# A change to a kernel

A Trainium2 kernel in Tile for eight cores. Each change is traced through the code before it is run; then its result is given, and at the end why.

## The inputs

From the reference program:

~~~python
D_MODEL = 1024
BATCH = 1
SEQ = 512
DEPTH = 2
GRID_W = 64
CTX_LEN = 256
N_EVEN = (DEPTH + 1) // 2
N_ODD = DEPTH // 2
EPS = 1e-6
CHUNK = 128
D_A = D_MODEL
A_GROUPS = 8
A_GROUP_DIM = D_A // A_GROUPS
D_B = D_MODEL
HYENA_ORDER = 2
SHORT_CONV = 3
FILTER_EMB = 33
FILTER_BANDS = (FILTER_EMB - 1) // 2
FILTER_HIDDEN = 64
DECAY_TARGET = 1e-2
FAST_DECAY_PCT = 0.3
SLOW_DECAY_PCT = 1.5
MIN_DECAY = math.log(DECAY_TARGET) / SLOW_DECAY_PCT
MAX_DECAY = math.log(DECAY_TARGET) / FAST_DECAY_PCT
D_IN_EVEN = 2 * D_A + (HYENA_ORDER + 1) * D_B
HEAD_DIM = 128
N_HEADS = D_MODEL // HEAD_DIM
N_KV_HEADS = 2
GQA_GROUP = N_HEADS // N_KV_HEADS
Q_BLOCK = 128
ROPE_THETA = 10000.0
D_QKV = (N_HEADS + 2 * N_KV_HEADS) * HEAD_DIM
D_FF = ((8 * D_MODEL + 3 * 256 - 1) // (3 * 256)) * 256
kernel_name = 'hybrid_gmlp_hyena_gqa_prefix_dit'
_first_inputs = setup_float32
_narrow_inputs = setup_float32
~~~

The reference program's inputs, by name, type and shape, before any split over the cores:

~~~text
x: bfloat16 [1, 512, 1024]
c: bfloat16 [1, 1024]
ctx: bfloat16 [1, 256, 1024]
c_ctx: bfloat16 [1024]
mod_w: bfloat16 [2, 1024, 6144]
mod_b: bfloat16 [2, 6144]
norm1_g: bfloat16 [2, 1024]
norm2_g: bfloat16 [2, 1024]
ffn_w_gu: bfloat16 [2, 1024, 5632]
ffn_w_down: bfloat16 [2, 2816, 1024]
even_w_in: bfloat16 [1, 1024, 5120]
gmlp_ln_g: bfloat16 [1, 1024]
gmlp_ln_b: bfloat16 [1, 1024]
gmlp_w_s: bfloat16 [1, 8, 128, 128]
gmlp_b_s: bfloat16 [1, 8, 128]
hyena_conv_w: bfloat16 [1, 3, 3072]
hyena_conv_b: bfloat16 [1, 3072]
hyena_f_w1: bfloat16 [1, 33, 64]
hyena_f_b1: bfloat16 [1, 64]
hyena_f_w2: bfloat16 [1, 64, 64]
hyena_f_b2: bfloat16 [1, 64]
hyena_f_w3: bfloat16 [1, 64, 4096]
hyena_freq: bfloat16 [1, 2, 64]
hyena_skip: bfloat16 [1, 2, 1024]
even_w_out: bfloat16 [1, 2048, 1024]
attn_w_qkv: bfloat16 [1, 1024, 1536]
attn_q_g: bfloat16 [1, 128]
attn_k_g: bfloat16 [1, 128]
attn_w_o: bfloat16 [1, 1024, 1024]
final_g: bfloat16 [1024]
~~~

## The kernel

This version passes the check below. Parts that the changes do not touch are left out, as marked.

~~~python
import contextlib
import math
import numpy as np
import concourse.bass as bass
from concourse import mybir
from concourse.replica_groups import get_cc_xor_peer_info
from concourse.libnrt import PhysicalAddress, get_dma_mask_from_physical, logical_to_physical_core_id
F32 = mybir.dt.float32
BF16 = mybir.dt.bfloat16
F16 = mybir.dt.float16
I32 = mybir.dt.int32
ACTF = mybir.ActivationFunctionType
OP = mybir.AluOpType
AX = mybir.AxisListType
ALL = ("core_a", "core_b", "hbm")
GROUPS = [list(range(8))]
NL, NCX = 512, 256
NT = NL + NCX
FF = 2816
FH = FF // 2
NM = FH // 128
# ... lines 22 to 29 stand in the diff
        "gmlp_b_s": (None, ALL, None),
        "hyena_skip": (None, None, ALL),
        "ffn_w_down": (None, "hbm", None),
    }
def _tables():
    t = np.arange(512, dtype=np.float64)
# ... lines 36 to 49 left out
    dft = np.concatenate([kt(cos), kt(sin), kt(sf), kt(cf), si, sic], axis=1).astype(np.float16)
# ... lines 51 to 62 left out
    zf = np.concatenate([z1, z2, z3], axis=1)
# ... lines 64 to 67 left out
    dec = np.exp(-tl[:, None] * deltas[None, :])
    dec = dec.reshape(6, 128, 8, 128).transpose(2, 1, 0, 3).reshape(8, 128, 768).astype(np.float16)
# ... lines 70 to 79 left out
    ident = np.eye(128)
# ... lines 81 to 83 left out
def kernel(tc, ins, outs):
    nc = tc.nc
    dft_np, zf_np, dec_np, rope_np, misc_np = _tables()
    dft_d = nc.inline_tensor(dft_np, name="dftc")
    zf_d = nc.inline_tensor(zf_np, name="zfeat")
# ... lines 89 to 91 left out
    V, S, G, T, SP = nc.vector, nc.scalar, nc.gpsimd, nc.tensor, nc.sync
    with contextlib.ExitStack() as st:
        wp = st.enter_context(tc.sbuf_pool(name="wts", bufs=1))
        hys = st.enter_context(contextlib.ExitStack())
        hx = hys.enter_context(tc.sbuf_pool(name="hx", bufs=1))
        hy = hys.enter_context(tc.sbuf_pool(name="hy", bufs=1))
        tp = hys.enter_context(tc.sbuf_pool(name="tmp", bufs=1))
        ps = st.enter_context(tc.psum_pool(name="ps", bufs=1))
        def ptile(shape, dt, tag, bufs=None, name=None):
            return ps.tile(shape, dt, tag=tag, bufs=bufs, name=name or tag)
        def mmp(shape, dt=F32, name="mmp"):
            return ptile(shape, dt, "mm", 5, name)
        def tpp(shape, dt=BF16, name="tpp"):
            return ptile(shape, dt, "tp", 2, name)
        def smp(shape, dt=F32, name="smp"):
            return ptile(shape, dt, "sm", 1, name)
        def after(dma, event):
            info = mybir.DependencyInfo(mybir.DependencyClass.Sync, mybir.DependencyReason.DATA)
            tc.add_manual_dep(dma.ins, event.ins.name, info, reason="load window")
        def ld(event, out, in_):
            d = SP.dma_start(out=out, in_=in_)
            if event is not None:
                after(d, event)
        pid = SP.partition_id()
        misc = wp.tile([128, 384], F16, name="misc")
        Rc = wp.tile([16, 128], BF16, name="Rc")
        Rv1 = wp.tile([28, 128], BF16, name="Rv1")
        Rv2 = wp.tile([42, 128], BF16, name="Rv2")
# ... lines 120 to 150 stand in the diff
                in_=ins["hyena_f_w3"].rearrange("o h (a c) -> (o h) a c", a=4)[:, :, bass.ds(pid * 128, 128)],
            )
        SP.dma_start(
# ... lines 154 to 168 stand in the diff
        ldrow("sk", 2, ins["hyena_skip"][0])
        ldrow("lng", 1, ins["gmlp_ln_g"][:, :])
        ldrow("lnb", 1, ins["gmlp_ln_b"][:, :])
        ldrow("n2", 16, ins["norm2_g"].rearrange("l (k p) -> (l k) p", p=128))
        ldrow("fg", 8, ins["final_g"].rearrange("(k p) -> k p", p=128))
# ... lines 174 to 183 stand in the diff
        Sf = dft[:, 4096:5120].rearrange("p (k f) -> p k f", k=4)
        Cf = dft[:, 5120:6144].rearrange("p (k f) -> p k f", k=4)
        Si = dft[:, 6144:6656]
        Sic = dft[:, 6656:6912]
        wsn = hy.tile([128, 128], BF16, name="wsn")
        bsb = hy.tile([128, 128], BF16, name="bsb")
        guv = ins["ffn_w_gu"].rearrange("l (k p) (g f) -> l p k g f", p=128, g=2)
        hb_id = pid % 2
        def load_gu(l, g, t, event, h0=0, h1=4):
            for h in range(h0, h1):
                ld(event, t[:, 2 * h : 2 * h + 2], guv[l, :, 2 * h : 2 * h + 2, g, bass.ds(hb_id * FH, FH)])
# ... lines 195 to 201 stand in the diff
        V.tensor_copy(identb[:], ident)
        onesb = wp.tile([128, 128], BF16, name="onesb")
        V.memset(onesb[:], 1.0)
        onesf = wp.tile([128, 128], F32, name="onesf")
        V.memset(onesf[:], 1.0)
        epsc = wp.tile([128, 1], F32, name="epsc")
        V.memset(epsc[:], 1e-6)
        exb = wp.tile([128, 1], F32, name="exb")
        V.memset(exb[:], -20 * math.log(2.0))
# ... lines 211 to 275 stand in the diff
            T.matmul(sp_[:], lhsT=onesf[:], rhs=ab[:], start=True, stop=True)
            sinv = wp.tile([128, 2], F32, name=f"sinv{l}{which}")
            V.tensor_scalar(sinv[:], sp_[:], 1.0 / 1024.0, 1e-30, OP.mult, OP.max)
            ss = wp.tile([128, 2], F32, name=f"ss{l}{which}")
            V.reciprocal(ss[:], sinv[:])
            gv = gg[:].rearrange("p a k c -> p (a k) c")
# ... lines 282 to 453 stand in the diff
            for ti, tab in enumerate((Ct, St)):
                p = mmp([128, 4, 128], name="zp")
                for j in range(nj):
                    for t in range(nj):
                        w = ctab(tab, g, t, 128 * j, 128)
                        if ti == 1 and j == 0:
# ... lines 460 to 471 left out
            y = tp.tile([128, 2, 4, 128], BF16, tag="yy", bufs=2, name="yy")
            V.tensor_tensor(y[:, 0, 0:nj], pc[:, 0, 0:nj], pq[:, 0, 0:nj], OP.subtract)
            V.tensor_tensor(y[:, 1, 0:nj], pc[:, 1, 0:nj], pq[:, 1, 0:nj], OP.add)
            return y
        def itab(ti, g, j, lo, n):
            if ti == 1 and j == 0:
# ... lines 478 to 484 stand in the diff
        r1T = totok(r116, 2)
        z1T = hy.tile([128, 6, 128], BF16, name="z1T")
        g1T = hy.tile([128, 6, 128], BF16, name="g1T")
        for g in range(2):
            nj = NJ[g]
            y = spectrum(vbT, g, 0)
            p = mmp([128, 4, 128], name="yp")
            for t in range(nj):
                for i in range(2 * nj):
                    ti, j = divmod(i, nj)
                    T.matmul(p[:, t], lhsT=itab(ti, g, j, 128 * t, 128), rhs=y[:, ti, j], start=(i == 0), stop=(i == 2 * nj - 1))
            sl = slice(TOFF[g], TOFF[g] + nj)
# ... lines 497 to 528 left out
        for g, (a, b) in enumerate(SEG):
            n = b - a
            nj = NJ[g]
# ... lines 532 to 544 left out
        with tc.collective(replica_groups=GROUPS, shared_outs=[yall[:]], sems=2) as cc:
            inc = cc.remote_dma_broadcast_einops(yall[:, 0], ybuf[:, 0], remote_sem=cc.sems[0], rearrange="R p S f -> S p R f")
# ... lines 547 to 550 left out
            for g, (a, b) in enumerate(SEG):
                nj = NJ[g]
                n = b - a
                y = spectrum(z1T, g, 1)
                p = mmp([128, 512], name="y2p")
                for i in range(2 * nj):
# ... lines 557 to 563 stand in the diff
                    ybuf[:, 1, :, o0:o1],
                    tz[:, 0:n].rearrange("p (s t) -> p s t", s=8),
                    r2[:, a:b].rearrange("p (s t) -> p s t", s=8),
                    OP.add,
                )
# ... lines 569 to 579 stand in the diff
        tp = st.enter_context(tc.sbuf_pool(name="tmp2", bufs=2, reuse_waits="tile"))
# ... lines 581 to 587 stand in the diff
        wo = at.tile([128, 8, 1024], BF16, name="wo")
        SEGS = ((0, 64, 0), (64, 96, 1))
        class Norm:
            def __init__(self, l, which, segs):
                self.segs, self.w = segs, segs[-1][1]
# ... lines 593 to 611 left out
            def finish(self, dst, nextf):
                rs, w = self.rstd(), self.w
                warm(nextf, rs[0:1, 0:1])
                for eng, k0, k1 in ((V, 0, 4), (G, 4, 8)):
                    n = k1 - k0
                    eng.tensor_tensor(
                        self.xg[:, k0:k1, 0:w], self.xg[:, k0:k1, 0:w], rs[:, 0:w].unsqueeze(1).to_broadcast([128, n, w]), OP.mult
                    )
                    for a, b, c in self.segs:
                        eng.tensor_tensor(
                            dst[:, k0:k1, a:b], self.xg[:, k0:k1, a:b], self.sh[:, k0:k1, c : c + 1].to_broadcast([128, n, b - a]), OP.add
# ... lines 623 to 629 stand in the diff
            p = mmp([128, 96], name="op")
            for i in range(16):
                a, r = divmod(i, 8)
                T.matmul(p[:], lhsT=wout[:, a * 8 + r, 128 * m : 128 * m + 128], rhs=yall[:, a, r], start=(i == 0), stop=(i == 15))
            ev = gated_add(p, m, 0, 16, SEGS)
# ... lines 635 to 639 left out
        def root_of(arm):
            dst = logical_to_physical_core_id(arm.logical - arm.logical % 8, arm.node_id_4)
            return PhysicalAddress.from_phys(dst, node_id=arm.node_id_4), get_dma_mask_from_physical(int(arm) % 128, dst)
        def pair_send(cc, arm, dst, src, sem):
            peer = get_cc_xor_peer_info(arm.logical, 1, node_id_4=arm.node_id_4)
            cc.remote_dma(
                dst, src, remote_sem=sem, pid=peer.peer_pid, routing_id=peer.peer_routing_id, dma_engine_mask=peer.peer_dma_mask
            )
            return bin(peer.peer_dma_mask).count("1")
        def ffn(l, segs, norm, after_add, hook):
# ... lines 650 to 653 left out
            with tc.collective(replica_groups=GROUPS, shared_outs=[h2[:, 1]], sems=1, alternate_barrier_sems=True) as cc:
                for arm in tc.SwitchCoreId([mybir.EngineType.Pool], n=128):
                    n = pair_send(cc, arm, h2[:, 1], h2[:, 0], cc.sems[0])
                cc.wait_inc(cc.sems[0], n, acquire=[h2[:, 1]])
# ... lines 658 to 677 left out
            pb = at.tile([128, 8, w], BF16, tag="pb", name=f"pb{l}")
            rb = at.tile([128, 8, w], BF16, tag="rb", name=f"rb{l}")
            with tc.collective(replica_groups=GROUPS, shared_outs=[rb[:]], sems=2, alternate_barrier_sems=True) as cc:
                for m in range(8):
                    p = mmp([128, 2, w], name="dnp")
# ... lines 683 to 689 stand in the diff
                        n = pair_send(cc, arm, rb[:, 4 * h : 4 * h + 4], pb[:, 4 * h : 4 * h + 4], cc.sems[h])
                for h in range(2):
                    cc.wait_inc(cc.sems[h], n, acquire=[rb[:, 4 * h : 4 * h + 4]])
            for h in range(2):
                e = V.tensor_tensor(xT[:, 4 * h : 4 * h + 4, 0:w], xT[:, 4 * h : 4 * h + 4, 0:w], rb[:, 4 * h : 4 * h + 4], OP.add)
                after_add(4 * h, 4 * h + 4)
            return e
# ... lines 697 to 708 stand in the diff
                wov_ = ins["attn_w_o"].rearrange("o (k p) n -> p (o k) n", p=128)
                ld(ev, wo[:, 0:4], wov_[:, 0:4])
                ld(ev, wo[:, 4:8], wov_[:, 4:8])
            if mt == NM - 1:
                gate.append(wp.tile([128, 8, FH], BF16, tag="gu0", name="gate1"))
# ... lines 714 to 719 left out
        ev = ffn(0, SEGS, norm, feed1, hook0)
# ... lines 721 to 789 left out
        with tc.collective(replica_groups=GROUPS, shared_outs=[kall[:], vall[:]], sems=2) as cc:
            i1 = cc.remote_dma_broadcast_einops(vall[:], vsb[:], remote_sem=cc.sems[1], repeat="R p f -> S p R f")
            qk_norm_rope(kp, 2, 96, 1, kf, "k")
            i0 = cc.remote_dma_broadcast_einops(kall[:], kf[:].rearrange("p a t -> p (a t)"), remote_sem=cc.sems[0], repeat="R p f -> S p R f")
            qk_norm_rope(qp, 8, 64, 0, qf, "q")
            cc.wait_inc(cc.sems[0], i0, acquire=[kall[:]])
            cc.wait_inc(cc.sems[1], i1, acquire=[vall[:]])
# ... lines 797 to 821 left out
                dn.append(at.tile([128, NM, 1024], BF16, tag="dn", name="dn1"))
# ... lines 823 to 846 left out
        oall = wp.tile([64, 8, 2, 512], BF16, tag="wbig", name="oall")
# ... lines 848 to 879 left out
        for eng, k0, k1 in ((V, 0, 4), (G, 4, 8)):
# ... lines 881 to 887 left out
        with tc.collective(replica_groups=GROUPS, shared_outs=[oall[:]], sems=2, alternate_barrier_sems=True) as cc:
            for arm in tc.SwitchCoreId([mybir.EngineType.Pool], n=512):
                r = arm.logical % 8
                if r:
                    phys, mask = root_of(arm)
                    for h in range(2):
                        cc.remote_dma(
                            oall[:, r, h], osb[:, h], remote_sem=cc.sems[h], pid=phys.pnc, routing_id=phys.rid, dma_engine_mask=mask
                        )
                else:
                    cc.wait_entry_barrier(synchronizes=[])
# ... lines 899 to 902 left out
                    for h in range(2):
                        cc.wait_inc(cc.sems[h], n, acquire=[oall[:, :, h]])
# ... lines 905 to 908 left out
~~~

## The check

Each version is built for the chip and then run in the instruction-level simulator with its race detector on. The run must end, and the outputs must be finite and agree with the reference within bounds. A version can fail by a data race, a semaphore race, a deadlock, NaN or inf, wrong values, a read of memory that it has not written, or a refusal by the build. The simulator fills memory that was never written with NaN and refuses most reads of bytes that still belong to an earlier tile. Tile gives a tile its slot at its first write; tiles of one tag take their slots in the order in which the code first writes them, while other ready work may be reordered; a deadlock over slots is found when the kernel is built. The race detector takes semaphore waits and drains, with what follows from them, as order. Queue order serves between TensorE's matmuls and transposes, except in the row-tile case below; on another engine it does not order a compute instruction's write after an earlier compute instruction's read, whatever the distance. It also counts as data races, when nothing orders them, two engines on one PSUM bank and 32-partition quadrant, reads included; two matmuls from different row tiles of one tiling mode into one bank and quadrant; and two Pool instructions in which different Q7 cores both read or both write the same 16 partitions, the cores being counted from each operand's start partition. A wait on an engine's compute instruction covers its earlier compute instructions. Most reads of SBUF or PSUM bytes last written under another tensor's name are refused, padding included.

## Change 1, to the kernel above

~~~diff
--- before.py
+++ after.py
@@ -22,8 +22,6 @@
 MAGIC = 12582912.0
 def input_shard_spec():
     return {
-        "mod_w": (None, None, ALL),
-        "mod_b": (None, ALL),
         "gmlp_ln_g": (None, ALL),
         "gmlp_ln_b": (None, ALL),
         "gmlp_w_s": (None, ALL, None, None),
@@ -120,31 +118,37 @@
         Rf = hx.tile([4, 128], BF16, name="Rf")
         SP.dma_start(out=Rc[0:8, :], in_=ins["c"].rearrange("o (k p) -> (o k) p", p=128))
         S.dma_start(out=misc[:], in_=misc_d[:, :])
-        SP.dma_start(out=Rc[8:16, :], in_=ins["c_ctx"].rearrange("(k p) -> k p", p=128))
-        S.dma_start(out=Rv1[0:12, :], in_=ins["mod_b"].rearrange("l (q p) -> (l q) p", p=128))
+        S.dma_start(out=Rc[8:16, :], in_=ins["c_ctx"].rearrange("(k p) -> k p", p=128))
+        xo = hx.tile([96, 1024], BF16, name="xo")
+        SP.dma_start(out=xo[0:64, :], in_=ins["x"][0][bass.ds(pid * 64, 64), :])
+        SP.dma_start(out=xo[64:96, :], in_=ins["ctx"][0][bass.ds(pid * 32, 32), :])
+        mbv = ins["mod_b"]
         S.dma_start(out=Rv1[12:28, :], in_=ins["norm1_g"].rearrange("l (k p) -> (l k) p", p=128))
-        modw = [hy.tile([128, 8, 768], BF16, tag="M12", name="modw0")]
         mwv = ins["mod_w"].rearrange("l (k p) n -> l p k n", p=128)
-        xs = hy.tile([128, 6, 1024], BF16, tag="A12", name="xs")
-        xv = ins["x"].rearrange("o (t p) d -> p (o t) d", p=128)
-        cv = ins["ctx"].rearrange("o (t p) d -> p (o t) d", p=128)
+        modwa = hy.tile([128, 8, 256], BF16, tag="M12", name="modwa")
+        gate, up, dn = [], [], []
+        modwb = wp.tile([128, 8, 512], BF16, tag="gu0", name="modwb")
+        modw = [[modwa[:], modwb[:]]]
+        zf = hx.tile([33, 3, NT], BF16, name="zf")
         w1t = hx.tile([33, 64], BF16, name="w1t")
-        zf = hx.tile([33, 3, NT], BF16, name="zf")
-        S.dma_start(out=zf[:].rearrange("p a b -> p (a b)"), in_=zf_d[:, :])
+        w2b = hx.tile([128, 64], BF16, name="w2b")
         w3p = hx.tile([128, 2, 4, 128], BF16, name="w3p")
         G.memset(w3p[:], 0.0)
-        w2b = hx.tile([128, 64], BF16, name="w2b")
         dec = hx.tile([128, 6, 128], F16, name="dec")
-        SP.dma_start(out=xs[:, 0:2], in_=xv[:, 0:2])
+        win = wp.tile([128, 8, 5, 128], BF16, tag="W12", name="win")
+        wiv = ins["even_w_in"].rearrange("o (k p) (s c) -> p (o k) s c", p=128, s=5)
+        slots = [2, 3, 4, 0, 1]
+        SP.dma_start(out=modwa[:], in_=mwv[0, :, :, bass.ds(pid * 256, 256)])
+        S.dma_start(out=zf[:].rearrange("p a b -> p (a b)"), in_=zf_d[:, :])
         SP.dma_start(out=w1t[:], in_=ins["hyena_f_w1"][0])
         SP.dma_start(out=Rf[0:1, 0:64], in_=ins["hyena_f_b1"][:, :])
         SP.dma_start(out=Rf[1:2, 0:64], in_=ins["hyena_f_b2"][:, :])
         SP.dma_start(out=Rf[2:4, 0:64], in_=ins["hyena_freq"][0])
-        SP.dma_start(out=xs[:, 2:4], in_=xv[:, 2:4])
-        for i in range(2):
-            SP.dma_start(out=w2b[64 * i : 64 * i + 64, :], in_=ins["hyena_f_w2"][0])
-        SP.dma_start(out=xs[:, 4:6], in_=cv)
-        SP.dma_start(out=modw[0][:, :, 0:384], in_=mwv[0, :, :, 0:384])
+        for l in range(2):
+            SP.dma_start(out=Rv1[2 * l : 2 * l + 2, :], in_=mbv[l, bass.ds(pid * 256, 256)].rearrange("(q p) -> q p", p=128))
+            SP.dma_start(out=Rv1[4 + 4 * l : 8 + 4 * l, :], in_=mbv[l, bass.ds(pid * 512 + 2048, 512)].rearrange("(q p) -> q p", p=128))
+        for h in range(2):
+            SP.dma_start(out=w2b[64 * h : 64 * h + 64, :], in_=ins["hyena_f_w2"][0])
         for i in range(2):
             SP.dma_start(
                 out=w3p[64 * i : 64 * i + 64, i],
@@ -154,15 +158,16 @@
             out=dec[:].rearrange("p a b -> p (a b)"),
             in_=dec_d.rearrange("r p f -> (r p) f")[bass.ds(pid * 128, 128), :],
         )
-        SP.dma_start(out=modw[0][:, :, 384:768], in_=mwv[0, :, :, 384:768])
-        G.tensor_copy(Rf[:, 64:128], Rf[:, 0:64])
+        def load_win(ev, *which):
+            for i in which:
+                ld(ev, win[:, :, i], wiv[:, :, slots[i], bass.ds(pid * 128, 128)])
+        RV = {"modba": (1, 0), "modbb": (1, 4), "n1": (1, 12)}
         row = [0]
-        RV = {"modb": (1, 0), "n1": (1, 12)}
-        def ldrow(key, n, src, eng=SP):
+        def ldrow(key, n, src):
             a = row[0]
             row[0] += n
             RV[key] = (2, a)
-            eng.dma_start(out=Rv2[a : a + n, :], in_=src)
+            ld(None, Rv2[a : a + n, :], src)
         cwv = ins["hyena_conv_w"].rearrange("o k (t c) -> (o k t) c", t=3)
         ldrow("cw", 9, cwv[:, bass.ds(pid * 128, 128)])
         ldrow("cb", 3, ins["hyena_conv_b"].rearrange("o (t c) -> (o t) c", t=3)[:, bass.ds(pid * 128, 128)])
@@ -174,10 +179,8 @@
         ldrow("qg", 1, ins["attn_q_g"][:, :])
         ldrow("kg", 1, ins["attn_k_g"][:, :])
         assert row[0] == 42, row
-        win = wp.tile([128, 8, 5, 128], BF16, tag="W12", name="win")
-        wiv = ins["even_w_in"].rearrange("o (k p) (s c) -> p (o k) s c", p=128, s=5)
-        slots = [2, 3, 4, 0, 1]
-        xo = hx.tile([96, 1024], BF16, name="xo")
+        load_win(None, 0)
+        G.tensor_copy(Rf[:, 64:128], Rf[:, 0:64])
         dft = hy.tile([128, 4 * 512 * 2 + 4 * 256 * 2 + 512 + 256], F16, tag="A12", name="dft")
         Ct = dft[:, 0:2048].rearrange("p (k f) -> p k f", k=4)
         St = dft[:, 2048:4096].rearrange("p (k f) -> p k f", k=4)
@@ -195,7 +198,6 @@
         def load_dn(l, t, event, k0=0, k1=NM):
             v = ins["ffn_w_down"][l].rearrange("(k p) n -> p k n", p=128)
             ld(event, t[:, k0:k1], v[:, k0:k1])
-        gate, up, dn = [wp.tile([128, 8, FH], BF16, tag="gu0", name="gate0")], [], []
         ident = misc[:, 0:128]
         swap = misc[:, 128:256]
         identb = wp.tile([128, 128], BF16, name="identb")
@@ -211,65 +213,49 @@
         dummy = wp.tile([1, 8], F32, name="dummy")
         def warm(func, dep):
             S.activation(dummy[:, 0:1], dep, func, scale=0.0)
-        def nrsqrt(dst, src, scale, eps, shape):
+        def nrsqrt(dst, src, scale, eps, shape, its=2):
             a = tp.tile(shape, F32, tag="nra", name="nra")
             t = tp.tile(shape, F32, tag="nrt", name="nrt")
             V.tensor_scalar(a[:], src, scale, eps, OP.mult, OP.add)
             V.tensor_scalar(dst.bitcast(I32), a[:].bitcast(I32), 1, None, OP.logical_shift_right)
             V.tensor_scalar(dst.bitcast(I32), dst.bitcast(I32), -1, 0x5F3759DF, OP.mult, OP.add)
-            for _ in range(3):
+            for _ in range(its):
                 V.tensor_tensor(t[:], dst, dst, OP.mult)
                 V.scalar_tensor_tensor(t[:], t[:], -0.5, a[:], OP.mult, OP.mult)
                 V.scalar_tensor_tensor(dst, t[:], 1.5, dst, OP.add, OP.mult)
-        cT = tpp([128, 16], name="cT")
-        T.transpose(cT[:], Rc[:], identb[0:16, 0:16])
-        csil = wp.tile([128, 16], F32, name="csil")
-        S.activation(csil[:], cT[:], ACTF.Silu)
-        cm = wp.tile([128, 8, 4], BF16, name="cm")
-        chi = cm[:, :, 0:2].rearrange("p k c -> p c k")
-        clo = cm[:, :, 2:4].rearrange("p k c -> p c k")
-        csv = csil[:].rearrange("p (c k) -> p c k", c=2)
-        V.tensor_copy(chi, csv)
-        V.tensor_tensor(clo, csv, chi, OP.subtract)
-        fvp = tpp([128, 4], name="fvp")
-        T.transpose(fvp[:], Rf[:], identb[0:4, 0:4])
-        fv = hx.tile([128, 4], F32, name="fv")
-        V.tensor_copy(fv[:], fvp[:])
-        V.tensor_scalar(fv[:, 2:4], fv[:, 2:4], 1.0 / (2 * math.pi), None, OP.mult)
-        vp = tpp([128, 28], name="vp")
-        T.transpose(vp[:], Rv1[:], identb[0:28, 0:28])
-        vecs1 = wp.tile([128, 28], F32, name="vecs1")
-        V.tensor_copy(vecs1[:], vp[:])
         vecs2 = wp.tile([128, 42], F32, name="vecs2")
         def vec(key, i=0, n=1):
             w, a = RV[key]
             return (vecs1 if w == 1 else vecs2)[:, a + i : a + i + n]
-        modT = []
+        modT = {}
         NRM = {}
-        def mod_mm(l):
-            mp = smp([128, 6, 4], name=f"mp{l}")
-            for q in range(6):
+        def mod_mm(l, part):
+            n, key = ((2, "modba"), (4, "modbb"))[part]
+            w = modw[l][part]
+            mp = smp([128, n, 4], name=f"mp{l}{part}")
+            for q in range(n):
                 for k in range(8):
-                    T.matmul(mp[:, q], lhsT=modw[l][:, k, 128 * q : 128 * q + 128], rhs=cm[:, k], start=(k == 0), stop=(k == 7))
-            ml = wp.tile([128, 6, 2], F32, name=f"ml{l}")
-            b = vec("modb", 6 * l, 6).unsqueeze(2).to_broadcast([128, 6, 2])
-            mh = wp.tile([128, 6, 2], F32, name=f"mh{l}")
+                    T.matmul(mp[:, q], lhsT=w[:, k, 128 * q : 128 * q + 128], rhs=cm[:, k], start=(k == 0), stop=(k == 7))
+            ml = wp.tile([128, n, 2], F32, name=f"ml{l}{part}")
+            b = vec(key, n * l, n).unsqueeze(2).to_broadcast([128, n, 2])
+            mh = wp.tile([128, n, 2], F32, name=f"mh{l}{part}")
             V.tensor_tensor(mh[:], mp[:, :, 0:2], b, OP.add)
             V.tensor_tensor(ml[:], mp[:, :, 2:4], mh[:], OP.add)
-            mT = wp.tile([128, 8, 12], F32, name=f"modT{l}")
-            with tc.collective(replica_groups=GROUPS, shared_outs=[mT[:]], sems=1) as cc:
-                inc = cc.remote_dma_broadcast_einops(
-                    mT[:], ml[:].rearrange("p a b -> p (a b)"), remote_sem=cc.sems[0], repeat="R p f -> S p R f"
-                )
-                cc.wait_inc(cc.sems[0], inc, acquire=[mT[:]])
-            modT.append(mT[:].rearrange("p r (a c) -> p (r a) c", c=2))
+            mT = wp.tile([128, 8, 2 * n], F32, name=f"modT{l}{part}")
+            modT[l, part] = mT[:].rearrange("p r (a c) -> p (r a) c", c=2)
+            return mT, ml
+        def mod_send(cc, sem, mT, ml):
+            return cc.remote_dma_broadcast_einops(
+                mT[:], ml[:].rearrange("p a b -> p (a b)"), remote_sem=sem, repeat="R p f -> S p R f"
+            )
+        def md(l, j, n=1):
+            return modT[l, 0][:, j : j + n] if j < 16 else modT[l, 1][:, j - 16 : j - 16 + n]
         def mod_gain(l, which):
             key, jsh, jsc = (("n1", 0, 8), ("n2", 24, 32))[which]
-            m = modT[l]
             gg = wp.tile([128, 2, 8, 2], F32, name=f"gs{l}{which}")
             nb = vec(key, 8 * l, 8).unsqueeze(2).to_broadcast([128, 8, 2])
-            got = V.scalar_tensor_tensor(gg[:, 0], m[:, jsc : jsc + 8], 1.0, nb, OP.add, OP.mult)
-            V.tensor_copy(gg[:, 1], m[:, jsh : jsh + 8])
+            got = V.scalar_tensor_tensor(gg[:, 0], md(l, jsc, 8), 1.0, nb, OP.add, OP.mult)
+            V.tensor_copy(gg[:, 1], md(l, jsh, 8))
             ab = wp.tile([128, 2], F32, name=f"ab{l}{which}")
             V.tensor_reduce(ab[:], gg[:].rearrange("p a k c -> p c a k"), AX.XY, OP.add, apply_absolute_value=True)
             sp_ = smp([128, 2], name="sp")
@@ -282,172 +268,219 @@
             V.tensor_tensor(gv, gv, ss[:].unsqueeze(1).to_broadcast([128, 16, 2]), OP.mult)
             NRM[l, which] = (gg[:, 0], gg[:, 1], sinv, ss)
             return got
-        mod_mm(0)
-        ev = mod_gain(0, 0)
-        for i in (4, 0, 1, 2, 3):
-            ld(ev, win[:, :, i], wiv[:, :, slots[i], bass.ds(pid * 128, 128)])
-            if i == 4:
-                ld(ev, dft[:, 0:2048], dft_d[:, 0:2048])
-                ld(ev, dft[:, 2048:4096], dft_d[:, 2048:4096])
-                ld(ev, dft[:, 4096:], dft_d[:, 4096:])
+        SEG = ((0, NL), (NL, NT))
+        hX = hy.tile([128, 8 * NT], F16, tag="X12", name="hX")
+        hTl = hX[:, 0:4096].rearrange("p (r k t) -> p r k t", r=8, k=8)
+        hTc = hX[:, 4096:6144].rearrange("p (r k t) -> p r k t", r=8, k=8)
+        hT = hy.tile([128, 8, NT], F16, name="hT")
+        own = hy.tile([128, 8, 64], F16, name="own")
+        ownc = hy.tile([128, 8, 32], F16, name="ownc")
+        wout = wp.tile([128, 16, 1024], BF16, tag="wbig", name="wout")
+        wov = ins["even_w_out"].rearrange("o (k p) n -> p (o k) n", p=128)
+        hsd = hx.tile([128, 2, 6, 256], BF16, tag="hsd", name="hsd")
+        hs, hdf = hsd[:, 0], hsd[:, 1]
+        with tc.manual_schedule(engines={mybir.EngineType.PE, mybir.EngineType.Activation, mybir.EngineType.DVE}):
+            cT = tpp([128, 16], name="cT")
+            T.transpose(cT[:], Rc[:], identb[0:16, 0:16])
+            csil = wp.tile([128, 16], F32, name="csil")
+            S.activation(csil[:], cT[:], ACTF.Silu)
+            cm = wp.tile([128, 8, 4], BF16, name="cm")
+            chi = cm[:, :, 0:2].rearrange("p k c -> p c k")
+            clo = cm[:, :, 2:4].rearrange("p k c -> p c k")
+            csv = csil[:].rearrange("p (c k) -> p c k", c=2)
+            V.tensor_copy(chi, csv)
+            V.tensor_tensor(clo, csv, chi, OP.subtract)
+            xj = hx.tile([96, 1024], BF16, tag="hd", name="xj")
+            ssx = hx.tile([96, 1], F32, name="ssx")
+            S.activation(xj[:], xo[:], ACTF.Square, accum_out=ssx[:])
+            rsx = hx.tile([96, 1], F32, name="rsx")
+            nrsqrt(rsx[:], ssx[:], 1.0 / 1024, 1e-6, [96, 1])
+            xn = hx.tile([96, 1024], F16, name="xn")
+            V.tensor_scalar(xn[:], xo[:], rsx[:], None, OP.mult)
+            vp = tpp([128, 28], name="vp")
+            T.transpose(vp[:], Rv1[:], identb[0:28, 0:28])
+            xnp = tpp([128, 8, 96], F16, name="xnp")
+            for k in range(8):
+                T.transpose(xnp[:, k], xn[:, 128 * k : 128 * k + 128], ident[0:96, 0:96])
+            S.copy(own[:], xnp[:, :, 0:64])
+            xsent = S.copy(ownc[:], xnp[:, :, 64:96])
+            vecs1 = wp.tile([128, 28], F32, name="vecs1")
+            V.tensor_copy(vecs1[:], vp[:])
+            mTa, mla = mod_mm(0, 0)
+            with tc.collective(replica_groups=GROUPS, shared_outs=[hTl, hTc, mTa[:]], sems=3) as cc:
+                im = mod_send(cc, cc.sems[2], mTa, mla)
+                il = cc.remote_dma_broadcast_einops(
+                    hX[:, 0:4096].rearrange("p (r f) -> p r f", r=8), own[:].rearrange("p k t -> p (k t)"), remote_sem=cc.sems[0], repeat="R p f -> S p R f"
+                )
+                ic = cc.remote_dma_broadcast_einops(
+                    hX[:, 4096:6144].rearrange("p (r f) -> p r f", r=8), ownc[:].rearrange("p k t -> p (k t)"), remote_sem=cc.sems[1], repeat="R p f -> S p R f"
+                )
+                cc.wait_inc(cc.sems[2], im, acquire=[mTa[:]])
+                cc.wait_inc(cc.sems[0], il, acquire=[hTl])
+                cc.wait_inc(cc.sems[1], ic, acquire=[hTc])
+            fvp = tpp([128, 4], name="fvp")
+            T.transpose(fvp[:], Rf[:], identb[0:4, 0:4])
+            fv = hx.tile([128, 4], F32, name="fv")
+            V.tensor_copy(fv[:], fvp[:])
+            V.tensor_scalar(fv[:, 2:4], fv[:, 2:4], 1.0 / (2 * math.pi), None, OP.mult)
+            w1p = hx.tile([33, 2, 128], BF16, name="w1p")
+            G.memset(w1p[:], 0.0)
+            G.tensor_copy(w1p[:, 0, 0:64], w1t[:])
+            G.tensor_copy(w1p[:, 1, 64:128], w1t[:])
+            w2f = hx.tile([128, 128], F32, name="w2f")
+            G.memset(w2f[:], 0.0)
+            G.tensor_copy(w2f[0:64, 0:64], w2b[0:64, :])
+            G.tensor_copy(w2f[64:128, 64:128], w2b[64:128, :])
+            def sin_layer(dst, mms, i):
+                p = mmp([128, 384], name="sinp")
+                for n, (lhsT, rhs) in enumerate(mms):
+                    T.matmul(p[:], lhsT=lhsT, rhs=rhs, start=(n == 0), stop=(n == len(mms) - 1))
+                arg = hx.tile([128, 384], F32, tag="sarg", name="sarg")
+                V.tensor_scalar(arg[:], p[:], fv[:, i : i + 1], fv[:, 2 + i : 3 + i], OP.add, OP.mult)
+                kk = hx.tile([128, 384], F32, tag="skk", name="skk")
+                V.tensor_scalar(kk[:], arg[:], MAGIC, None, OP.add)
+                V.scalar_tensor_tensor(kk[:], kk[:], MAGIC, arg[:], OP.subtract, OP.subtract)
+                S.activation(dst[:], kk[:], ACTF.Sin, scale=-6.283185)
+            hid1 = hx.tile([128, 384], F32, name="hid1")
+            sin_layer(hid1, [(w1p[:, h], zf[:, i, 384 * h : 384 * h + 384]) for h in range(2) for i in range(3)], 0)
+            ev = mod_gain(0, 0)
+            GS0, SH0, INV0, _ = NRM[0, 0]
+            for k in range(8):
+                V.tensor_scalar(
+                    hT[:, k, 0:NL].rearrange("p (r t) -> p r t", r=8), hTl[:, :, k], GS0[:, k, 0:1], SH0[:, k, 0:1], OP.mult, OP.add
+                )
+                S.activation(
+                    hT[:, k, NL:NT].rearrange("p (r t) -> p r t", r=8), hTc[:, :, k], ACTF.Identity, scale=GS0[:, k, 1:2], bias=SH0[:, k, 1:2]
+                )
+            hid2 = hx.tile([128, 384], F16, name="hid2")
+            sin_layer(hid2, [(w2f[:], hid1[:])], 1)
+            vp2 = tpp([128, 42], name="vp2")
+            T.transpose(vp2[:], Rv2[:], identb[0:42, 0:42])
+            V.tensor_copy(vecs2[:], vp2[:])
+            cwe = wp.tile([128, 9, 2], F32, name="cwe")
+            V.tensor_tensor(cwe[:], vec("cw", 0, 9).unsqueeze(2).to_broadcast([128, 9, 2]), INV0[:].unsqueeze(1).to_broadcast([128, 9, 2]), OP.mult)
+            hb = []
+            hbt = hy.tile([128, 3, NT], F32, tag="M12", name="hbt")
+            m4 = hy.tile([128, 4, NT], F32, tag="X12", name="m4")
+            r1, r2, sg, uT = m4[:, 0], m4[:, 1], m4[:, 2], m4[:, 3]
+            v16 = hx.tile([128, 3, NT], BF16, tag="hd", name="v16")
+            vb16, x116, r116 = v16[:, 0], v16[:, 1], v16[:, 2]
+            tT = hx.tile([128, 3, 6, 128], BF16, name="tT")
+            def totok(src, i, scales=None):
+                d = tT[:, i]
+                p = tpp([128, 6, 128], name="ttp")
+                for t in range(6):
+                    T.transpose(p[:, t], src[:, 128 * t : 128 * t + 128], identb[:])
+                if scales is None:
+                    S.copy(d[:], p[:])
+                else:
+                    S.mul(d[:, 0:4], p[:, 0:4], scales[0])
+                    S.mul(d[:, 4:6], p[:, 4:6], scales[1])
+                return d
+            def inproj(s):
+                ht = hbt[:, s]
+                for g, (a, b) in enumerate(SEG):
+                    n = b - a
+                    p = mmp([128, 512], name="ip")
+                    for k in range(8):
+                        T.matmul(p[:, 0:n], lhsT=win[:, k, s], rhs=hT[:, k, a:b], start=(k == 0), stop=(k == 7))
+                    S.activation(ht[:, a:b], p[:, 0:n], ACTF.Identity, bias=vec("cb", s), scale=cwe[:, 3 + s, g : g + 1])
+                    V.scalar_tensor_tensor(ht[:, a + 1 : b], p[:, 0 : n - 1], cwe[:, s, g : g + 1], ht[:, a + 1 : b], OP.mult, OP.add)
+                    V.scalar_tensor_tensor(ht[:, a : b - 1], p[:, 1:n], cwe[:, 6 + s, g : g + 1], ht[:, a : b - 1], OP.mult, OP.add)
+                return ht
+            vb = inproj(0)
+            hd = hx.tile([128, 6, 4, 128], BF16, tag="hd", name="hd")
+            habs = hx.tile([128, 6, 4, 128], BF16, name="habs")
+            for t in range(6):
+                p = mmp([128, 4, 128], name="hp")
+                T.matmul(p[:], lhsT=hid2[:, 128 * (t % 3) : 128 * (t % 3) + 128], rhs=w3p[:, t // 3], start=True, stop=True)
+                V.tensor_tensor(hd[:, t], p[:], dec[:, t].unsqueeze(1).to_broadcast([128, 4, 128]), OP.mult)
+                if t in (0, 4):
+                    V.memset(hd[0:1, t, 2:4], 0.0)
+                S.activation(habs[:, t], hd[:, t], ACTF.Abs)
+                if t in (3, 5):
+                    sl = slice(0, 4) if t == 3 else slice(4, 6)
+                    V.tensor_tensor(hs[:, sl], hd[:, sl, 0:2].rearrange("p t a c -> p t (a c)"), hd[:, sl, 2:4].rearrange("p t a c -> p t (a c)"), OP.add)
+                    G.tensor_tensor(hdf[:, sl], hd[:, sl, 0:2].rearrange("p t a c -> p t (a c)"), hd[:, sl, 2:4].rearrange("p t a c -> p t (a c)"), OP.subtract)
+            junk2 = hx.tile([128, 128], BF16, name="junk2")
+            gv = hy.tile([128, 6, 128], F32, name="gv")
+            st_ = wp.tile([128, 2, 6], F32, name="st_")
+            for t in range(6):
+                g = 0 if t < 4 else 1
+                p = mmp([128, 512], name="vp2")
+                for k in range(8):
+                    T.matmul(p[:, 0:128], lhsT=hT[:, k, 128 * t : 128 * t + 128], rhs=win[:, k, 4], start=(k == 0), stop=(k == 7))
+                S.activation(gv[:, t], p[:, 0:128], ACTF.Gelu, scale=INV0[:, g : g + 1], accum_out=st_[:, 0, t : t + 1])
+                V.scalar_tensor_tensor(junk2[:], gv[:, t], 1.0, gv[:, t], OP.mult, OP.mult, accum_out=st_[:, 1, t : t + 1])
+            xop = tpp([128, 8, 96], name="xop")
+            for k in range(8):
+                T.transpose(xop[:, k], xo[:, 128 * k : 128 * k + 128], identb[0:96, 0:96])
+            xT = wp.tile([128, 8, 96], F32, name="xT")
+            S.copy(xT[:], xop[:])
+            G.tensor_copy(vb16[:], vb)
+            vbT = totok(vb16, 0)
+            l1p = smp([128, 2, 2], name="l1p")
+            for g, ts in enumerate((range(4), range(4, 6))):
+                for o in range(2):
+                    for t in ts:
+                        for fb in range(2):
+                            T.matmul(
+                                l1p[:, g, o : o + 1],
+                                lhsT=habs[:, t, 2 * fb + o],
+                                rhs=onesb[:, 0:1],
+                                start=(t == ts[0] and fb == 0),
+                                stop=(t == ts[-1] and fb == 1),
+                            )
+            invT = wp.tile([128, 2, 2], F32, name="invT")
+            V.reciprocal(invT[:], l1p[:])
+            invn = wp.tile([128, 2], F32, name="invn")
+            for g in range(2):
+                V.tensor_scalar(invn[:, g : g + 1], invT[:, g, 1:2], 1.0 / (512, 256)[g], None, OP.mult)
+        load_win(ev, 4, 1)
+        ld(ev, dft[:, 0:2048], dft_d[:, 0:2048])
+        ld(ev, dft[:, 2048:4096], dft_d[:, 2048:4096])
+        ld(ev, dft[:, 4096:], dft_d[:, 4096:])
+        ld(ev, modwb[:], mwv[0, :, :, bass.ds(pid * 512 + 2048, 512)])
+        load_win(ev, 2, 3)
         ld(ev, wsn[:], ins["gmlp_w_s"][0, 0])
         ld(ev, bsb[:], ins["gmlp_b_s"][0].to_broadcast([128, 128]))
-        ld(ev, xo[0:64, :], ins["x"][0][bass.ds(pid * 64, 64), :])
-        ld(ev, xo[64:96, :], ins["ctx"][0][bass.ds(pid * 32, 32), :])
-        GS0, SH0, INV0, _ = NRM[0, 0]
-        wout = wp.tile([128, 16, 1024], BF16, tag="wbig", name="wout")
-        wov = ins["even_w_out"].rearrange("o (k p) n -> p (o k) n", p=128)
-        for i in range(4):
-            ld(ev, wout[:, 4 * i : 4 * i + 4], wov[:, 4 * i : 4 * i + 4])
-        ssx = wp.tile([128, 6], F32, name="ssx")
-        junk = hx.tile([128, 1024], BF16, name="junk")
-        junk2 = hx.tile([128, 1024], BF16, name="junk2")
-        for t in range(6):
-            if t % 2 == 0:
-                S.activation(junk[:], xs[:, t], ACTF.Square, accum_out=ssx[:, t : t + 1])
-            else:
-                V.scalar_tensor_tensor(junk2[:], xs[:, t], 1.0, xs[:, t], OP.mult, OP.mult, accum_out=ssx[:, t : t + 1])
-        rsx = wp.tile([128, 6], F32, name="rsx")
-        nrsqrt(rsx[:], ssx[:], 1.0 / 1024, 1e-6, [128, 6])
-        xn = hy.tile([128, 6, 1024], F16, tag="X12", name="xn")
-        for t in range(6):
-            V.tensor_scalar(xn[:, t], xs[:, t], rsx[:, t : t + 1], None, OP.mult)
-        w1p = hx.tile([33, 2, 128], BF16, name="w1p")
-        G.memset(w1p[:], 0.0)
-        G.tensor_copy(w1p[:, 0, 0:64], w1t[:])
-        G.tensor_copy(w1p[:, 1, 64:128], w1t[:])
-        w2f = hx.tile([128, 128], F32, name="w2f")
-        G.memset(w2f[:], 0.0)
-        G.tensor_copy(w2f[0:64, 0:64], w2b[0:64, :])
-        G.tensor_copy(w2f[64:128, 64:128], w2b[64:128, :])
-        def sin_layer(dst, mms, i):
-            p = mmp([128, 384], name="sinp")
-            for n, (lhsT, rhs) in enumerate(mms):
-                T.matmul(p[:], lhsT=lhsT, rhs=rhs, start=(n == 0), stop=(n == len(mms) - 1))
-            arg = hx.tile([128, 384], F32, tag="sarg", name="sarg")
-            V.tensor_scalar(arg[:], p[:], fv[:, i : i + 1], fv[:, 2 + i : 3 + i], OP.add, OP.mult)
-            kk = hx.tile([128, 384], F32, tag="skk", name="skk")
-            V.tensor_scalar(kk[:], arg[:], MAGIC, None, OP.add)
-            V.scalar_tensor_tensor(kk[:], kk[:], MAGIC, arg[:], OP.subtract, OP.subtract)
-            S.activation(dst[:], kk[:], ACTF.Sin, scale=-6.283185)
-        hid1 = hx.tile([128, 384], F32, name="hid1")
-        sin_layer(hid1, [(w1p[:, h], zf[:, i, 384 * h : 384 * h + 384]) for h in range(2) for i in range(3)], 0)
-        hid2 = hx.tile([128, 384], F16, name="hid2")
-        sin_layer(hid2, [(w2f[:], hid1[:])], 1)
-        hd = hx.tile([128, 6, 4, 128], BF16, tag="hd", name="hd")
-        lp = [None, None]
-        invn = hy.tile([128, 2, 256], F32, name="invn")
-        for t in range(6):
-            p = mmp([128, 4, 128], name="hp")
-            T.matmul(p[:], lhsT=hid2[:, 128 * (t % 3) : 128 * (t % 3) + 128], rhs=w3p[:, t // 3], start=True, stop=True)
-            V.tensor_tensor(hd[:, t], p[:], dec[:, t].unsqueeze(1).to_broadcast([128, 4, 128]), OP.mult)
-            if t in (0, 4):
-                V.memset(hd[0:1, t, 2:4], 0.0)
-            habs = hx.tile([128, 4, 128], BF16, tag="habs", bufs=2, name="habs")
-            S.activation(habs[:], hd[:, t], ACTF.Abs)
-            g = 0 if t < 4 else 1
-            if t in (0, 4):
-                lp[g] = mmp([128, 512], name="l1p")
-            T.matmul(lp[g][:], lhsT=onesb[:], rhs=habs[:], start=(t in (0, 4)), stop=(t in (3, 5)))
-            if t in (3, 5):
-                l1 = tp.tile([128, 256], F32, tag="l1", name="l1")
-                S.copy(l1[:], lp[g][:, 0:256])
-                V.tensor_tensor(l1[:], l1[:], lp[g][:, 256:512], OP.add)
-                V.reciprocal(invn[:, g], l1[:])
-        hT = hy.tile([128, 8, NT], F16, name="hT")
-        SEG = ((0, NL), (NL, NT))
-        for k in range(8):
-            xp = tpp([128, NT], F16, name="xp")
-            for t in range(6):
-                T.transpose(xp[:, 128 * t : 128 * t + 128], xn[:, t, 128 * k : 128 * k + 128], ident)
-            for c, (a, b) in enumerate(SEG):
-                if k % 2:
-                    V.tensor_scalar(hT[:, k, a:b], xp[:, a:b], GS0[:, k, c : c + 1], SH0[:, k, c : c + 1], OP.mult, OP.add)
-                else:
-                    S.activation(hT[:, k, a:b], xp[:, a:b], ACTF.Identity, scale=GS0[:, k, c : c + 1], bias=SH0[:, k, c : c + 1])
-        hsd = hx.tile([128, 2, 6, 256], BF16, tag="hsd", name="hsd")
-        hs, hdf = hsd[:, 0], hsd[:, 1]
-        hf_ = hd[:, :, 0:2].rearrange("p t a c -> p t (a c)")
-        hb_ = hd[:, :, 2:4].rearrange("p t a c -> p t (a c)")
-        V.tensor_tensor(hs, hf_, hb_, OP.add)
-        V.tensor_tensor(hdf, hf_, hb_, OP.subtract)
         def ctab(tab, g, k, lo, n):
             if g == 0:
                 return tab[:, k, lo : lo + n]
             return tab[:, k, 2 * lo : 2 * (lo + n) : 2]
         NJ = (4, 2)
         TOFF = (0, 4)
+        sta = wp.tile([128, 8, 12], F32, name="sta")
+        mTb, mlb = mod_mm(0, 1)
+        gate.append(wp.tile([128, 8, FH], BF16, tag="gu0", name="gate0"))
+        with tc.collective(replica_groups=GROUPS, shared_outs=[sta[:], mTb[:]], sems=2) as cc:
+            im = mod_send(cc, cc.sems[1], mTb, mlb)
+            inc = cc.remote_dma_broadcast_einops(sta[:], st_[:].rearrange("p a b -> p (a b)"), remote_sem=cc.sems[0], repeat="R p f -> S p R f")
+            cc.wait_inc(cc.sems[0], inc, acquire=[sta[:]])
+            cc.wait_inc(cc.sems[1], im, acquire=[mTb[:]])
+        sts = wp.tile([128, 2, 6], F32, name="sts")
+        ev = V.tensor_reduce(sts[:].rearrange("p a b -> p (a b)"), sta[:].rearrange("p r f -> p f r"), AX.X, OP.add)
+        for i in range(4):
+            ld(ev, wout[:, 4 * i : 4 * i + 4], wov[:, 4 * i : 4 * i + 4])
+        load_gu(0, 0, gate[0], ev)
         H = []
         for g in range(2):
             nj = NJ[g]
-            h = hy.tile([128, 2, 3, nj, 128], F16, name=f"H{g}")
+            h = hy.tile([128, 2, 3, nj, 128], BF16, name=f"H{g}")
             H.append(h)
             for ti, (tab, src) in enumerate(((Ct, hs), (St, hdf))):
                 for j in range(nj):
                     p = mmp([128, 2, 128], name="fp")
                     for t in range(nj):
                         T.matmul(p[:].rearrange("p a c -> p (a c)"), lhsT=ctab(tab, g, t, 128 * j, 128), rhs=src[:, TOFF[g] + t], start=(t == 0), stop=(t == nj - 1))
-                    V.tensor_tensor(h[:, :, ti, j], p[:], invn[:, g].rearrange("p (a c) -> p a c", a=2), OP.mult)
+                    (V.tensor_copy if (j + ti) % 2 else S.copy)(h[:, :, ti, j], p[:])
             p = mmp([128, 2, 128], name="fp")
             for t in range(nj):
                 T.matmul(p[:].rearrange("p a c -> p (a c)"), lhsT=ctab(Cf, g, t, 0, 128), rhs=hs[:, TOFF[g] + t], start=(t == 0), stop=(t == nj - 1))
-            V.tensor_tensor(h[:, :, 2, 0], p[:], invn[:, g].rearrange("p (a c) -> p a c", a=2), OP.mult)
+            V.tensor_copy(h[:, :, 2, 0], p[:])
             G.tensor_copy(h[:, :, 2, 1:], h[:, :, 0, 1:])
             V.tensor_scalar(h[0:1, :, 0, 0], h[0:1, :, 0, 0], 0.5, None, OP.mult)
             V.tensor_scalar(h[0:1, :, 2, 0], h[0:1, :, 2, 0], 0.5, None, OP.mult)
-        vp2 = tpp([128, 42], name="vp2")
-        T.transpose(vp2[:], Rv2[:], identb[0:42, 0:42])
-        V.tensor_copy(vecs2[:], vp2[:])
-        gv = hy.tile([128, 6, 128], F32, name="gv")
-        st_ = wp.tile([128, 2, 6], F32, name="st_")
-        for t in range(6):
-            g = 0 if t < 4 else 1
-            p = mmp([128, 512], name="vp2")
-            for k in range(8):
-                T.matmul(p[:, 0:128], lhsT=hT[:, k, 128 * t : 128 * t + 128], rhs=win[:, k, 4], start=(k == 0), stop=(k == 7))
-            S.activation(gv[:, t], p[:, 0:128], ACTF.Gelu, scale=INV0[:, g : g + 1], accum_out=st_[:, 0, t : t + 1])
-            V.scalar_tensor_tensor(junk2[:, 0:128], gv[:, t], 1.0, gv[:, t], OP.mult, OP.mult, accum_out=st_[:, 1, t : t + 1])
-        sta = wp.tile([128, 8, 12], F32, name="sta")
-        with tc.collective(replica_groups=GROUPS, shared_outs=[sta[:]], sems=1) as cc:
-            inc = cc.remote_dma_broadcast_einops(sta[:], st_[:].rearrange("p a b -> p (a b)"), remote_sem=cc.sems[0], repeat="R p f -> S p R f")
-            cc.wait_inc(cc.sems[0], inc, acquire=[sta[:]])
-        sts = wp.tile([128, 2, 6], F32, name="sts")
-        ev = V.tensor_reduce(sts[:].rearrange("p a b -> p (a b)"), sta[:].rearrange("p r f -> p f r"), AX.X, OP.add)
-        load_gu(0, 0, gate[0], ev)
-        cwe = wp.tile([128, 9, 2], F32, name="cwe")
-        V.tensor_tensor(cwe[:], vec("cw", 0, 9).unsqueeze(2).to_broadcast([128, 9, 2]), INV0[:].unsqueeze(1).to_broadcast([128, 9, 2]), OP.mult)
-        hb = []
-        hbt = hy.tile([128, 3, NT], F32, tag="M12", name="hbt")
-        m4 = hy.tile([128, 4, NT], F32, tag="X12", name="m4")
-        r1, r2, sg, uT = m4[:, 0], m4[:, 1], m4[:, 2], m4[:, 3]
-        v16 = hx.tile([128, 3, NT], BF16, tag="hd", name="v16")
-        vb16, x116, r116 = v16[:, 0], v16[:, 1], v16[:, 2]
-        tT = hx.tile([128, 3, 6, 128], BF16, tag="hsd", name="tT")
-        def totok(src, i, scales=None):
-            d = tT[:, i]
-            p = tpp([128, 6, 128], name="ttp")
-            for t in range(6):
-                T.transpose(p[:, t], src[:, 128 * t : 128 * t + 128], identb[:])
-            if scales is None:
-                S.copy(d[:], p[:])
-            else:
-                S.mul(d[:, 0:4], p[:, 0:4], scales[0])
-                S.mul(d[:, 4:6], p[:, 4:6], scales[1])
-            return d
-        def inproj(s):
-            ht = hbt[:, s]
-            for g, (a, b) in enumerate(SEG):
-                n = b - a
-                p = mmp([128, 512], name="ip")
-                for k in range(8):
-                    T.matmul(p[:, 0:n], lhsT=win[:, k, s], rhs=hT[:, k, a:b], start=(k == 0), stop=(k == 7))
-                S.activation(ht[:, a:b], p[:, 0:n], ACTF.Identity, bias=vec("cb", s), scale=cwe[:, 3 + s, g : g + 1])
-                V.scalar_tensor_tensor(ht[:, a + 1 : b], p[:, 0 : n - 1], cwe[:, s, g : g + 1], ht[:, a + 1 : b], OP.mult, OP.add)
-                V.scalar_tensor_tensor(ht[:, a : b - 1], p[:, 1:n], cwe[:, 6 + s, g : g + 1], ht[:, a : b - 1], OP.mult, OP.add)
-            return ht
-        vb = inproj(0)
-        G.tensor_copy(vb16[:], vb)
-        vbT = totok(vb16, 0)
         def spectrum(zt, g, o):
             nj = NJ[g]
             zb = tp.tile([128, 2, 4, 128], BF16, tag="zb", bufs=2, name="zb")
@@ -478,7 +511,8 @@
                 return Si[:, lo : lo + n] if g == 0 else Sic[:, lo : lo + n]
             return ctab(Ct if ti == 0 else St, g, j, lo, n)
         x1 = inproj(1)
-        G.tensor_copy(x116[:], x1)
+        for g, (a, b) in enumerate(SEG):
+            G.tensor_scalar(x116[:, a:b], x1[:, a:b], invT[:, g, 0:1], None, OP.mult)
         x1T = totok(x116, 1, (1.0 / 512, 1.0 / 256))
         V.scalar_tensor_tensor(r1, vb, vec("sk", 0), x1, OP.mult, OP.mult)
         G.tensor_copy(r116[:], r1)
@@ -557,7 +591,7 @@
                     ti, j = divmod(i, nj)
                     T.matmul(p[:, 0:n], lhsT=y[:, ti, j], rhs=itab(ti, g, j, 0, n), start=(i == 0), stop=(i == 2 * nj - 1))
                 tz = tp.tile([128, 512], F32, tag="tz", name="tz")
-                V.scalar_tensor_tensor(tz[:, 0:n], p[:, 0:n], 1.0 / n, sg[:, a:b], OP.mult, OP.add)
+                V.scalar_tensor_tensor(tz[:, 0:n], p[:, 0:n], invn[:, g : g + 1], sg[:, a:b], OP.mult, OP.add)
                 V.tensor_tensor(tz[:, 0:n], tz[:, 0:n], x2[:, a:b], OP.mult)
                 o0, o1, w = OWN[g]
                 V.tensor_tensor(
@@ -569,11 +603,6 @@
             cc.remote_dma_broadcast_einops(yall[:, 1], ybuf[:, 1], remote_sem=cc.sems[1], rearrange="R p S f -> S p R f")
             cc.wait_inc(cc.sems[0], inc, acquire=[yall[:, 0]])
             cc.wait_inc(cc.sems[1], inc, acquire=[yall[:, 1]])
-        xop = tpp([128, 8, 96], name="xop")
-        for k in range(8):
-            T.transpose(xop[:, k], xo[:, 128 * k : 128 * k + 128], identb[0:96, 0:96])
-        xT = wp.tile([128, 8, 96], F32, name="xT")
-        S.copy(xT[:], xop[:])
         mod_gain(0, 1)
         hys.close()
         at = st.enter_context(tc.sbuf_pool(name="att", bufs=1, reuse_waits="tile"))
@@ -581,7 +610,8 @@
         up.append(at.tile([128, 8, FH], BF16, tag="gu1", name="up0"))
         dn.append(at.tile([128, NM, 1024], BF16, tag="dn", name="dn0"))
         load_gu(0, 1, up[0], None)
-        modw.append(wp.tile([128, 8, 768], BF16, tag="W12", name="modw1"))
+        modw1 = wp.tile([128, 8, 768], BF16, tag="W12", name="modw1")
+        modw.append([modw1[:, :, 0:256], modw1[:, :, 256:768]])
         wqkv = wp.tile([128, 8, 1536], BF16, tag="wbig", name="wqkv")
         wqv = ins["attn_w_qkv"].rearrange("o (k p) n -> p (o k) n", p=128)
         rope = at.tile([128, 2, 96], F32, name="rope")
@@ -623,7 +653,7 @@
                         )
         def gated_add(p, m, l, j, segs):
             for a, b, c in segs:
-                e = V.scalar_tensor_tensor(xT[:, m, a:b], p[:, a:b], modT[l][:, j + m, c : c + 1], xT[:, m, a:b], OP.mult, OP.add)
+                e = V.scalar_tensor_tensor(xT[:, m, a:b], p[:, a:b], md(l, j + m)[:, 0, c : c + 1], xT[:, m, a:b], OP.mult, OP.add)
             return e
         norm = Norm(0, 1, SEGS)
         for m in range(8):
@@ -683,7 +713,7 @@
                     for mt in range(NM):
                         T.matmul(p[:], lhsT=dn[l][:, mt, 128 * m : 128 * m + 128], rhs=act[:, mt], start=(mt == 0), stop=(mt == NM - 1))
                     for a, b, c in segs:
-                        S.activation(pb[:, m, a:b], p[:, 1, a:b], ACTF.Copy, scale=modT[l][:, 40 + m, c : c + 1])
+                        S.activation(pb[:, m, a:b], p[:, 1, a:b], ACTF.Copy, scale=md(l, 40 + m)[:, 0, c : c + 1])
                     gated_add(p[:, 0], m, l, 40, segs)
                 for arm in tc.SwitchCoreId([mybir.EngineType.Pool], n=128):
                     for h in range(2):
@@ -697,12 +727,18 @@
         norm1 = None
         def hook0(mt, e):
             if mt == 0:
-                ld(e, modw[1][:], mwv[1])
+                ld(e, modw1[:, :, 0:256], mwv[1, :, :, bass.ds(pid * 256, 256)])
+                ld(e, modw1[:, :, 256:768], mwv[1, :, :, bass.ds(pid * 512 + 2048, 512)])
                 ld(e, rope[:].rearrange("p a b -> p (a b)"), rope_d.rearrange("r p f -> (r p) f")[bass.ds(pid * 128, 128), :])
                 ld(e, wqkv[:, 0:4], wqv[:, 0:4])
                 ld(e, wqkv[:, 4:8], wqv[:, 4:8])
             if mt == 5:
-                mod_mm(1)
+                m0, m1 = mod_mm(1, 0), mod_mm(1, 1)
+                with tc.collective(replica_groups=GROUPS, shared_outs=[m0[0][:], m1[0][:]], sems=2) as cc:
+                    i0 = mod_send(cc, cc.sems[0], *m0)
+                    i1 = mod_send(cc, cc.sems[1], *m1)
+                    cc.wait_inc(cc.sems[0], i0, acquire=[m0[0][:]])
+                    cc.wait_inc(cc.sems[1], i1, acquire=[m1[0][:]])
             if mt == 9:
                 ev = mod_gain(1, 0)
                 mod_gain(1, 1)
~~~

### Trace

1. Hunks in order.
   - Spec: `mod_w` and `mod_b` lose their shards.
   - Loads: `Rc[8:16]` moves to the ACT queue. `xo` loads early. `modwa` takes tag M12, `modwb` takes tag gu0, and `xs` is gone. `Rv1` rows 0 to 11 are loaded in slices. `win` is allocated earlier.
   - `load_win` is new, `ldrow` goes through `ld`, and `RV` gains `modba` and `modbb`.
   - `load_win(None, 0)` is issued and `gate0` moves later.
   - `nrsqrt` takes two iterations. `mod_mm` is split in parts, with `mod_send` and `md`.
   - A `tc.manual_schedule` block over PE, Activation and DVE holds the normalisation, a three-semaphore collective into `hX` (tag X12) and `mTa`, the filter net, `inproj(0)`, the `gv` loop, `xop`, `totok` and `l1p`.
   - After the block come the `ld(ev, ...)` loads, the second modulation part joined with `sta`, and the `H` loop without `invn`.
   - `x116` is scaled by `invT`, `tz` by `invn`. `xop` leaves its old place. `modw1` is split, `gated_add` and `pb` use `md`, and `hook0` gets a two-semaphore collective.

2. Column arithmetic of the modulation. Part 0 of core r takes columns 256r to 256r+255, so blocks 2r and 2r+1. The view `"p r (a c) -> p (r a) c"` gives j = 2r+q, from 0 to 15. Part 1 starts at 2048 and takes 512r, giving j-16 = 4r+q, from 16 to 47. `md` splits at 16. The users ask for 0, 8 (part 0) and 16, 24, 32, 40 (part 1), each run of 8 staying on one side. The bias rows: `modba` 0:2 and 2:4, `modbb` 4:8 and 8:12, `n1` 12:28. These match `n * l`. The indices agree.

3. Are names defined before use? `mod_mm` closes over `cm` and `vec` over `vecs1`; both are assigned inside the block before `mod_mm(0, 0)` is called, and `V.tensor_copy(vecs1[:], vp[:])` stands one line above that call. `Rv2` rows sum to 9+3+2+1+1+16+8+1+1 = 42, so `assert row[0] == 42` holds.

4. Tag "hd" with one slot: `xj`, `hd` and `v16` share it. `v16` is created before `hd`, which raises the question of order. The first writes are: `xj` by the Square; `hd` at t = 0 by `V.tensor_tensor(hd[:, t], ...)`; `v16` by `G.tensor_copy(vb16[:], vb)`, after the `hd` loop. The last readers of `hd` are the `habs` activations and the `hs`/`hdf` sums, all earlier in the code. No cycle arises there. `tT` no longer shares "hsd", which matters because `hs` and `hdf` are now read by the `H` loop after `totok` writes `tT`.

5. Tags M12, X12 and gu0. `modwa` is read by `mod_mm(0, 0)` before `hbt` is first written in `inproj(0)`. `hX` is read by the `hT` loop before `m4` is written after the block. `modwb` is loaded with `ev` and read by `mod_mm(0, 1)`, and `gate0` is first written by `load_gu` later. These slots follow code order.

6. PSUM. `xnp` takes 8*96*2 = 1536 bytes, one bank, with fp16 in and out. `l1p` has four columns in one bank: group (0,0) runs t = 0 to 3 with fb 0 and 1, eight matmuls, then (0,1), then (1,0) and (1,1). Each start clears the bank's bits, as the Trainium skill's PSUM page states, but every earlier group has finished, so its data stays. The index `2 * fb + o` pairs a with a+2, as the old sum of columns 0:256 and 256:512 did. No loss there.

7. Now the writers of `win`, slot by slot. The tile is [128, 8, 5, 128], and its third axis is written by `ld(ev, win[:, :, i], ...)` for each i passed. The calls are:
   - `load_win(None, 0)`, before the block;
   - `load_win(ev, 4, 1)`, at the outer indent, after the block ends;
   - `load_win(ev, 2, 3)`, later still.

   The question is which slots the block reads.

8. Reads inside the block. `inproj(0)` uses `lhsT=win[:, k, s]` with s = 0: 16 matmuls on slot 0, written by the first call. The `gv` loop then runs at the inner indent with `rhs=win[:, k, 4]`. Its first trip, t = 0, k = 0, reads `win[:, 0, 4]`, and trips t = 3 and t = 5 read the same eight slices. Is there any write of slot 4 ahead of it in the code? The diff deletes the old loop `for i in (4, 0, 1, 2, 3)`, which loaded slot 4 first and stood before the `gv` loop. Its replacement is `load_win(ev, 4, 1)`, which follows the closing `V.tensor_scalar(invn[:, g : g + 1], ...)`. No other printed line writes slot 4.

9. Could the scheduler repair this by running the load early? Dependencies come from the traced order of accesses. A read traced before a write makes the write wait for the read, so the DMA into slot 4 is placed behind the 48 matmuls of the loop. `ev`, from `mod_gain(0, 0)`, only adds a lower bound. The load therefore cannot supply the matmuls on any schedule.

10. What do the matmuls see? `win` owns its slot since its slot 0 was written, and it is the first tile of tag W12, so no earlier tile of that tag filled those bytes. Slot 4 is memory never written, filled with NaN. That would go through `gv`, `st_` and `sta` to the outputs, but the read itself comes first.

11. The remaining places, briefly. `inproj(1)` comes after `load_win(ev, 4, 1)`, and slots 2 and 3 are loaded before the code that follows. `dft` is read only after its three loads, by the `H` loop. `G.tensor_scalar(x116[:, a:b], x1[:, a:b], invT[:, g, 0:1], ...)` has SBUF operands only, legal for Pool. `V.reciprocal(invT[:], l1p[:])` has one PSUM input. `xo` is loaded before the block and read by the Square and the `xop` transposes. Nothing there competes.

12. Weighing. The read of `win[:, k, 4]` before its load is certain on every schedule and stands early in the run; no race or deadlock was found ahead of it. The NaN that would spread is its consequence. The forecast is a read of memory that was never written.

Verdict before the run: it reads memory that it has not written, or goes out of bounds (chance of passing: 4 in 100).

### Result

The version read memory that it had not written, or went out of bounds.

~~~text
concourse.bass_interp.WorkerFailure: Worker process crashed during simulation: 1 (exit code 1), 2 (exit code 1), 3 (exit code 1), 4 (exit code 1), 5 (exit code 1), 6 (exit code 1), 7 (exit code 1), 8 (exit code 1)
Worker 1 raised RuntimeError: Attempt to read data for sbuf tensor win_131 (id: 19) accessed memory that's uninitialized
(The other workers' errors are in this exception's `raised`, and on stderr.)
~~~

## Trying a fix

Steps 7 to 9 found it: the message's uninitialized `win_131` is the tile `win`, whose slot 4 the `gv` loop reads before `load_win(ev, 4, 1)` writes it. That call must stand after `ev = mod_gain(0, 0)` and ahead of the loop, inside the block.

~~~diff
--- before.py
+++ after.py
@@ -345,4 +345,5 @@
             sin_layer(hid1, [(w1p[:, h], zf[:, i, 384 * h : 384 * h + 384]) for h in range(2) for i in range(3)], 0)
             ev = mod_gain(0, 0)
+            load_win(ev, 4, 1)
             GS0, SH0, INV0, _ = NRM[0, 0]
             for k in range(8):
@@ -437,5 +438,4 @@
             for g in range(2):
                 V.tensor_scalar(invn[:, g : g + 1], invT[:, g, 1:2], 1.0 / (512, 256)[g], None, OP.mult)
-        load_win(ev, 4, 1)
         ld(ev, dft[:, 0:2048], dft_d[:, 0:2048])
         ld(ev, dft[:, 2048:4096], dft_d[:, 2048:4096])
~~~

Slot 4 is now written before the 48 matmuls in code order, so they wait for its DMA. The load depends only on `ev`, which needs no `win` data, so no cycle arises, and no space is added. SP lies outside the manually scheduled engines. The main risk is a fault after the old stop that it hid, such as a race in the new collectives or wrong values from the moved scales; none is visible in the printed lines. Chance of passing: 83 in 100.

The patched version passed the check.

The patched version passed, which confirms that slot 4 lacked only an earlier writer and that no fault of the kinds the check reports lay behind the stop; it was not run on a chip. The patch cures the fault: the load now stands ahead of its reader, and `ev` still holds it back as the change intended. It gives up no printed part of the change, and the printed lines show no other slice read before its load.

## Why change 1 failed

The deciding rule comes from the order of the code and from the check's statement that a version can fail by a read of memory that it has not written: each slice that a matmul reads needs a writer placed ahead of its first reader, and an order that Tile derives from the code cannot turn a later write into an earlier one. Before the change, the loop `for i in (4, 0, 1, 2, 3)` gave all five slots that writer.

A chip would be harmed too: the failing order takes whatever bytes lie in slot 4 as the moving operand and feeds the result to `gv` and `st_` (not run).

The trace in hindsight. The forecast was right. Steps 7 and 8 decided it, by listing which `win` slots each `load_win` call writes and which ones the block reads; step 9 rightly ruled out the scheduler. The recounts agree: 16 matmuls in `inproj(0)`, 48 in the `gv` loop, 42 rows in `Rv2`, 1536 bytes for `xnp`, eight matmuls for the first `l1p` group.

Step 11 lists too few readers: `xo` is also read by the `V.tensor_scalar` that writes `xn`, and `dft` also by the `ctab` and `itab` operands after the `H` loop. Those reads follow their loads too, so its closing stands. The patched version keeps the tag sharing and the `l1p` groups of steps 4 to 6, so its pass fits their closings.

To carry over. When a change gathers compute into a block and leaves its loads behind, list for each slice of a tile the load that writes it and check that it stands before the first read, slot by slot.
